# A change to a kernel

A Trainium2 kernel in Tile. Each change is traced through the code before it is run; then its result is given, and at the end why.

## The inputs

From the reference program:

~~~python
D_MODEL = 2048
BATCH = 1
SEQ = 512
DEPTH = 1
HEAD_DIM = 128
N_HEADS = D_MODEL // HEAD_DIM
N_HEADS_A = N_HEADS // 2
N_HEADS_B = N_HEADS - N_HEADS_A
WIDTH_A = N_HEADS_A * HEAD_DIM
WIDTH_B = N_HEADS_B * HEAD_DIM
DIL_CONFIGS = ((128, 1), (512, 4), (2048, 16))
DIL_BLOCK = 128
NSA_KV_GROUPS = 2
NSA_HPG = N_HEADS_B // NSA_KV_GROUPS
KV_WIDTH_B = NSA_KV_GROUPS * HEAD_DIM
CMP_BLOCK = 32
CMP_STRIDE = 16
CMP_HIDDEN = 2 * HEAD_DIM
SEL_BLOCK = 64
SEL_TOP_N = 16
SEL_FORCED_LOCAL = 2
SEL_Q_CHUNK = 64
FORCE_BONUS = 1.0e3
WIN_SIZE = 512
WIN_BLOCK = 128
N_GATES = 3
FFN_HIDDEN = -(-(8 * D_MODEL) // (3 * 256)) * 256
RMS_EPS = 1e-6
NEG_INF = -1e30
COL_SIZES = (WIDTH_A, WIDTH_A, WIDTH_A,
             WIDTH_B,
             KV_WIDTH_B, KV_WIDTH_B,
             KV_WIDTH_B, KV_WIDTH_B,
             KV_WIDTH_B, KV_WIDTH_B,
             N_HEADS_B * N_GATES)
P_IN = sum(COL_SIZES)
kernel_name = "hybrid_dilated_nsa_swiglu_block"
def setup_inputs(seed: int = 0) -> dict:
    key = jax.random.key(seed)
    ks = jax.random.split(key, 20)
    f32 = jnp.float32
    nrm = lambda k, shape, fan_in: jax.random.normal(k, shape, f32) * (fan_in ** -0.5)
    gain = lambda k, shape: 1.0 + 0.02 * jax.random.normal(k, shape, f32)
    return {
        "x": jax.random.normal(ks[0], (BATCH, SEQ, D_MODEL), f32),
        "norm1_g": gain(ks[1], (DEPTH, D_MODEL)),
        "w_in": nrm(ks[2], (DEPTH, D_MODEL, P_IN), D_MODEL),
        "cmp_pe_k": 0.1 * jax.random.normal(ks[3], (DEPTH, CMP_BLOCK, HEAD_DIM), f32),
        "cmp_w1_k": nrm(ks[4], (DEPTH, CMP_BLOCK * HEAD_DIM, CMP_HIDDEN), CMP_BLOCK * HEAD_DIM),
        "cmp_w2_k": nrm(ks[5], (DEPTH, CMP_HIDDEN, HEAD_DIM), CMP_HIDDEN),
        "cmp_pe_v": 0.1 * jax.random.normal(ks[6], (DEPTH, CMP_BLOCK, HEAD_DIM), f32),
        "cmp_w1_v": nrm(ks[7], (DEPTH, CMP_BLOCK * HEAD_DIM, CMP_HIDDEN), CMP_BLOCK * HEAD_DIM),
        "cmp_w2_v": nrm(ks[8], (DEPTH, CMP_HIDDEN, HEAD_DIM), CMP_HIDDEN),
        "grp_norm_a": gain(ks[9], (DEPTH, WIDTH_A)),
        "grp_norm_b": gain(ks[10], (DEPTH, WIDTH_B)),
        "w_out": nrm(ks[11], (DEPTH, WIDTH_A + WIDTH_B, D_MODEL), WIDTH_A + WIDTH_B),
        "norm2_g": gain(ks[12], (DEPTH, D_MODEL)),
        "w_gate": nrm(ks[13], (DEPTH, D_MODEL, FFN_HIDDEN), D_MODEL),
        "w_up": nrm(ks[14], (DEPTH, D_MODEL, FFN_HIDDEN), D_MODEL),
        "w_down": nrm(ks[15], (DEPTH, FFN_HIDDEN, D_MODEL), FFN_HIDDEN),
        "final_g": gain(ks[16], (D_MODEL,)),
    }
def setup_inputs(seed=0):
    import zlib
    import numpy as np
    out = dict(_drawn_inputs(seed))
    spreads = {}
    factors = {'norm1_g': 2.71,
     'cmp_pe_k': 8.0,
     'grp_norm_a': 15.389,
     'grp_norm_b': 15.802,
     'norm2_g': 5.2,
     'final_g': 8.433,
     'cmp_pe_v': 3.109}
    for name, (base, spread) in spreads.items():
        noise = np.random.default_rng([zlib.crc32(name.encode()), seed]).standard_normal(out[name].shape)
        drawn = base * np.exp(spread * noise) if base else spread * noise
        out[name] = __import__('jax').numpy.asarray(drawn.astype(out[name].dtype))
    for name, factor in factors.items():
        out[name] = (out[name] * factor).astype(out[name].dtype)
    return out
~~~

## The kernel

This version passes the check below. Parts that the changes do not touch are left out, as marked.

~~~python
import math
from collections import deque
from contextlib import ExitStack
import numpy as np
import concourse.bass as bass
import concourse.tile as tile
from concourse import mybir
from concourse._compat import with_exitstack
F32 = mybir.dt.float32
F32R = mybir.dt.float32r
AF = mybir.ActivationFunctionType
OP = mybir.AluOpType
S = 512
D = 2048
KB = D // 128
HD = 128
NH = 8
FF = 5632
FB = FF // 128
PH = 4
PAIRS = 20
NCH = PAIRS // PH
FC = 2 * PAIRS
PASS2 = tuple(8 * b + a for a in range(8) for b in range(2))
EPS = 1e-6
BIG = 1e30
TWO = 2
AHEAD = (1, 2)
CLOSE = (1, 2, 3, 4)
OFF_QA, OFF_KA, OFF_VA, OFF_QB = 0, 1024, 2048, 3072
OFF_KC, OFF_VC, OFF_KS, OFF_VS, OFF_KW, OFF_VW, OFF_G = 4096, 4352, 4608, 4864, 5120, 5376, 5632
SM_G1, SM_G2, SM_GF, SM_GA, SM_GB, SM_PK, SM_PV = 0, 16, 32, 48, 56, 64, 96
NSM = 128
NCMP = 31
MH, ML, WH, WL = 32, 32, 16, 16
W1_AFTER = {"ks": (0, 0), "kw": (0, 3), "vs": (4, 3), "vw": (3, 3)}
def plan():
    p = [("c", u) for u in range(8)]
    n = 0
    for name in ("ks", "kw", "vs", "vw"):
        for half in range(2):
            p.append(("in", name, 0, half))
            for _ in range(W1_AFTER[name][half]):
                p.append(("w1", n))
                n += 1
    for j in range(NH):
        if j == 4:
            for name in ("ks", "kw", "vs", "vw"):
                for half in range(2):
                    p.append(("in", name, 1, half))
        for name in ("qb", "qa", "ka", "va"):
            for half in range(2):
                p.append(("in", name, j, half))
    for half in (1, 0):
        p += [("out", nb, half) for nb in (range(KB) if half else PASS2)]
    p += [("quad", f, q) for f in range(FB) for q in range(4)]
    p += [("dq", c, m, q) for c in range(NCH) for m in range(4) for q in range(4)]
    return p
IN_OFF = {"ks": OFF_KS, "kw": OFF_KW, "vs": OFF_VS, "vw": OFF_VW, "qb": OFF_QB, "qa": OFF_QA,
          "ka": OFF_KA, "va": OFF_VA}
@with_exitstack
def block_kernel(ctx: ExitStack, tc: tile.TileContext, xt, wst, wdn, smalls, wg, w2c, bias, ident_in, out):
# ... lines 63 to 66 left out
    base = ctx.enter_context(tc.tile_pool(name="base", bufs=1))
    wp = ctx.enter_context(tc.tile_pool(name="wp", bufs=1))
    ps = ctx.enter_context(tc.tile_pool(name="ps", bufs=1, space=bass.MemoryType.PSUM))
    scp = ctx.enter_context(tc.tile_pool(name="scp", bufs=1, space=bass.MemoryType.DRAM))
    def placed(pool, n, at, **kw):
        return pool.tile([128, n + 64], F32R, **kw)[:, at:at + n]
    sm = base.tile([128, NSM], F32, name="sm")
    ident = base.tile([128, 128], F32, name="ident")
    ones = base.tile([128, 128], F32, name="ones")
    slot = {x: base.tile([128, KB * S + 64], F32R, name="a" + x) for x in "hl"}
    ah = slot["h"][:, MH:MH + KB * S].rearrange("p (a b) -> p a b", b=S)
    al = slot["l"][:, ML:ML + KB * S].rearrange("p (a b) -> p a b", b=S)
    dve.memset(ones, 1.0)
    act.activation(ident[:, :1], ones[:, :1], AF.Copy)
    warm = ps.tile([128, 512], F32, tag="misc", name="warm")
    for _ in range(12):
        pe.matmul(warm[:, :128], ones, ones, start=True, stop=True)
    raws = {}
    state = {"load": 0, "split": 0}
    LA = 4
    free = {"raw": LA, "rawx": 0}
    tag_of = {}
    n_units = next(u for u, d in enumerate(units) if d[0] == "quad")
    loads = [(u, wst[u], None) for u in range(n_units)]
    for u in range(n_units, len(units), 4):
        a11, a21, a22, a12 = (wst[u + q] for q in range(4))
        loads += [((u, "A11"), a11, None), ((u, "Y"), a21, a22), ((u, "A12"), a12, None), ((u, "X"), a21, a11),
                  ((u, "A22"), a22, None)]
    loads += [(("fin", k), wdn[2 * k:2 * k + 2].rearrange("n p c -> p n c"), None) for k in range(KB // 2)]
    pools = {"raw": wp}
    def load_to(n):
        while state["load"] < min(n, len(loads)):
            tag = max(free, key=lambda t: (free[t], t))
            if not free[tag]:
                return
            free[tag] -= 1
            key, src, more = loads[state["load"]]
            t = pools[tag].tile([128, 1024], F32, tag=tag, name="raw", bufs=LA if tag == "raw" else 2)
            if key in (0, 1):
                for k in range(2):
                    c = slice(512 * k, 512 * k + 512)
                    sp.dma_start(t[:, c], src[:, c])
            elif len(src.shape) == 3:
                sp.dma_start(t.rearrange("p (n c) -> p n c", n=2), src)
            else:
                sp.dma_start(t, src)
            if more is not None:
                pool_e.dma_start(t, more, accum_op=OP.add)
            raws[key] = t
            tag_of[key] = tag
            state["load"] += 1
    def release(key):
        del raws[key]
        free[tag_of[key]] += 1
    late = {}
    lag = deque()
    ring = {}
    def wsplit(n, even):
        if n not in ring:
            ring.pop(n - 3, None)
            ring[n] = wp.tile([128, 2048 + 64], F32R, tag="w", name="w", bufs=3)
        at = MH if even else WH
        return ring[n][:, at:at + 1024], ring[n][:, at + 1024:at + 2048]
    class Job:
        def __init__(self, src, n=None, part=None, prep=None, load=None, dst=None, even=False, done=(), width=1024):
            self.src, self.n, self.part, self.prep, self.load, self.dst = src, n, part, prep, load, dst
            self.even, self.done, self.width = even, done, width
        def first(self):
            if self.load:
                self.load()
            if self.dst:
                self.h, self.l = self.dst()
            else:
                self.h, self.l = wsplit(self.n, self.even)
                if self.part is not None:
                    c = slice(512 * self.part, 512 * self.part + 512)
                    self.h, self.l = self.h[:, c], self.l[:, c]
            act.activation(self.h, self.src(), AF.Copy)
        def second(self):
            dve.tensor_tensor(self.l, self.src(), self.h.bitcast(F32), op=OP.subtract)
            for key in self.done:
                release(key)
    def half_of(u, k):
        return lambda: raws[u][:, 512 * k:512 * k + 512]
    jobs = []
    for u, d in enumerate(units[:n_units]):
        for k in range(2):
            jobs.append(Job(half_of(u, k), load=lambda u=u: load_to(u + 1), even=True, done=(u,) if k else ()))
    n_plain = len(jobs)
    k = 2 * units.index(("out", 0, 1))
    jobs[k + 1], jobs[k + 2] = jobs[k + 2], jobs[k + 1]
    for i, j in enumerate(jobs):
        j.n, j.part = i // 2, i % 2
    def split_to(n):
        while state["split"] < min(n + 1, n_plain + 1):
            i = state["split"]
            if i < n_plain:
                jobs[i].first()
            if i:
                jobs[i - 1].second()
            state["split"] += 1
    wide = {}
    turns = {}
    def mm3(o, wh, wl, mh, ml, start, stop):
        pe.matmul(o, wh, mh, start=start, stop=False)
        pe.matmul(o, wh, ml, start=False, stop=False)
        pe.matmul(o, wl, mh, start=False, stop=stop)
    pos = {"half": 0}
    side_hook = [lambda: None]
    def tick():
        i = pos["half"]
        pos["half"] += 1
        if i < n_plain:
            split_to(i + (AHEAD[i] if i < len(AHEAD) else 3))
        for f in turns.pop(i, ()):
            f()
        load_to(i // 2 + LA + (2 if i // 2 + LA + 2 > n_units else 0) if i < n_plain else len(loads))
        while lag and lag[0][0] <= i:
            lag.popleft()[1]()
        return i
    def next_half():
        i = tick()
        j = jobs[i] if i < n_plain else wide[i]
        return j.h, j.l
    def later(n, f):
        i = len(lag)
        while i and lag[i - 1][0] > pos["half"] + n:
            i -= 1
        lag.insert(i, (pos["half"] + n, f))
    def flush():
        while lag:
            lag.popleft()[1]()
    def run_unit(subs):
        for k in range(0, len(subs), 4):
            h, l = next_half()
            for s in range(4):
                o, mh, ml, st, sp_ = subs[k + s]
                mm3(o, h[:, 128 * s:128 * s + 128], l[:, 128 * s:128 * s + 128], mh, ml, st, sp_)
                if s % 2:
                    side_hook[0]()
    class Rsqrt:
        def __init__(self, cols, width, eps=None):
            nt = len(cols)
            p = ps.tile([128, 512], F32, tag="misc", name="prs")
# ... lines 211 to 213 left out
            rs = base.tile([128, 8, 8], F32, tag="rs", name="rs", bufs=2)
            self.rs = rs
            self.v, self.y, self.z = v, y, z = rs[:, 0, :nt], rs[:, 1, :nt], rs[:, 2, :nt]
            if eps is None:
                dve.tensor_scalar(v, p[:, :32 * nt:32], 1.0 / width, EPS, op0=OP.mult, op1=OP.add)
            else:
                dve.scalar_tensor_tensor(v, p[:, :32 * nt:32], 1.0 / width, eps, op0=OP.mult, op1=OP.add)
            act.activation(y, v, AF.Sqrt)
            dve.reciprocal(y, y)
            dve.scalar_tensor_tensor(z, y, -0.5, v, op0=OP.mult, op1=OP.mult)
            dve.tensor_tensor(z, z, y, op=OP.mult)
            dve.scalar_tensor_tensor(y, z, 1.5, y, op0=OP.add, op1=OP.mult)
        def invert(self):
            dve.tensor_tensor(self.z, self.v, self.y, op=OP.mult)
            dve.tensor_scalar(self.v, self.v, EPS, None, op0=OP.mult)
    class Spread:
        def __init__(self, col, on_act=False):
            self.n = col.shape[-1]
            self.r = base.tile([128, 512], F32, tag="r", name="r", bufs=2)
            for t in range(self.n):
                r = self.r[:, 128 * t:128 * t + 128]
                if on_act:
                    act.activation(r, ident, AF.Copy, scale=col[:, t:t + 1])
                else:
                    dve.tensor_scalar(r, ident, col[:, t:t + 1], None, op0=OP.mult)
        def __call__(self, copy=True, tag="misc", bufs=1):
            pb = ps.tile([128, 512], F32, tag=tag, name="prb", bufs=bufs)
            for t in range(self.n):
                c = slice(128 * t, 128 * t + 128)
                pe.matmul(pb[:, c], ones, self.r[:, c], start=True, stop=True)
            if not copy:
                return pb
            act.activation(self.r[:, :128 * self.n], pb[:, :128 * self.n], AF.Copy)
            return self.r
    def tokens(*accs):
        return [[a[:, 128 * t:128 * t + 128] for a in accs] for t in range(accs[0].shape[-1] // 128)]
    def split_act(i, src, gain):
        act.activation(ah[:, i, :], src, AF.Copy, scale=gain)
        dve.scalar_tensor_tensor(al[:, i, :], src, gain, ah[:, i, :].bitcast(F32), op0=OP.mult,
                                 op1=OP.subtract)
    attn = ExitStack()
    ap_ = attn.enter_context(tc.tile_pool(name="attn", bufs=1))
    osb = ap_.tile([128, KB, S], F32, name="osb")
    gates = ap_.tile([128, 4, 32], F32, name="gates")[:, :, :24]
    kc = ap_.tile([128, 64], F32, name="kc")
    acc = ap_.tile([128, 2, S], F32, name="acc")
    cmp_ = ExitStack()
    cp = cmp_.enter_context(tc.tile_pool(name="cmp", bufs=1))
    kvs = cp.tile([128, 2, 2, 16, 2, 2, 32], F32R, name="kvs")
    wgt = cp.tile([128, KB, 24], F32, name="wgt")
    wgs = cp.tile([128, KB, 2, 24], F32R, name="wgs")
# ... lines 265 to 268 left out
    def tmp(name="tmp"):
        return ap_.tile([128, S], F32, tag="tmp", name=name, bufs=3)
    act.dma_start(sm, smalls)
    xc = {}
    def load_x(k):
        t = tmp("xc")
        sp.dma_start(t, xt[k])
        xc[k] = t
# ... lines 277 to 279 left out
    pc = [ps.tile([128, 512], F32, tag=t, name="pc", bufs=2) for t in ("proj", "proj", "sc", "sc")]
    def square(k, x):
        t = acc[:, 0, :] if k == 0 else cp.tile([128, S], F32, tag="ku", name="xsq", bufs=2)
        act.activation(t, x, AF.Square)
        if k:
            dve.tensor_tensor(acc[:, 0, :], acc[:, 0, :], t, op=OP.add)
    for k in range(KB):
        x = xc.pop(k)
        split_act(k, x, sm[:, SM_G1 + k:SM_G1 + k + 1])
        later(0 if k < KB - 1 else -1, lambda k=k, x=x: square(k, x))
        if k + 2 < KB:
            load_x(k + 2)
# ... lines 292 to 298 left out
    dve.tensor_tensor(wgs[:, :, 1, :], wgt, wgs[:, :, 0, :].bitcast(F32), op=OP.subtract)
    split_to(pos["half"] + 4)
    r1 = Rsqrt(tokens(acc[:, 0, :]), D)
    pg = ps.tile([128, 512], F32, tag="o", name="pg")
    for k in range(KB):
        pe.matmul(pg[:48, :], wgs[:, k, :, :], ah[:, k, :], start=(k == 0), stop=False, skip_group_check=True)
        pe.matmul(pg[:24, :], wgs[:, k, 0, :], al[:, k, :], start=False, stop=(k == KB - 1), skip_group_check=True)
        if k == 11:
            r1 = Spread(r1.y)()
    tasks = deque()
    pend = []
    def kv_low():
        if pend:
            l, u, h = pend.pop()
            dve.tensor_tensor(l, u, h.bitcast(F32), op=OP.subtract)
    def kv_part(s, g, v):
        if not v:
            kv_src[0] = tmp()
            dve.tensor_tensor(kv_src[0].rearrange("p (i c) -> p c i", i=16),
# ... lines 318 to 321 left out
        u = cp.tile([128, S], F32, tag="ku", name="ku", bufs=2)
        uv = u.rearrange("p (i c) -> p i c", i=16)
        n = 32 - v
        if v:
            pool_e.memset(uv[:, :, 31:], 0.0)
        dve.tensor_tensor(uv[:, :, :n], tv[:, :, v:], sm[:, c:c + 16, None].to_broadcast([128, 16, n]), op=OP.add)
        h, l = (kvs[:, s, v, :, i, g, :] for i in range(2))
        act.activation(h, uv, AF.Copy)
        kv_low()
        pend.append((l, uv, h))
    kv_src = [None]
    for s in range(2):
        for g in range(2):
            for v in range(2):
                tasks.append(lambda s=s, g=g, v=v: kv_part(s, g, v))
    def task():
        (tasks.popleft() if tasks else kv_low)()
    side_hook[0] = task
    gated = []
    def gates_in():
        gated.append(tmp())
        dve.tensor_tensor(gated[0][:48, :], pg[:48, :], r1[:48, :], op=OP.mult)
    tasks.insert(2, gates_in)
    def gates_out():
        t = gated[0]
        p = ps.tile([128, 4, 128], F32, tag="misc", name="pgt")
        for b in range(4):
            pe.transpose(p[:, b, :48], t[:48, 128 * b:128 * b + 128], ident[:48, :48])
        act.activation(gates, p[:, :, :24], AF.Copy)
        dve.tensor_tensor(gates, gates, p[:, :, 24:48], op=OP.add)
        act.activation(gates, gates, AF.Sigmoid)
    hid = {}
    def w1_unit(n):
        s, i = divmod(n, 8)
        if n == 0:
            hid[0] = ps.tile([128, 512], F32, tag="t", name="phid", bufs=2)
            hid[1] = ps.tile([128, 512], F32, tag="t", name="phid", bufs=2)
# ... lines 359 to 370 left out
    def compressed(s):
        pt = ps.tile([128, 512], F32, tag="misc", name="phidt")
# ... lines 373 to 386 left out
        p2 = ps.tile([128, 512], F32, tag="misc", name="pcmp")
# ... lines 388 to 400 left out
    def in_unit(p, half):
        run_unit([(p, ah[:, 8 * half + k, :], al[:, 8 * half + k, :], half == 0 and k == 0,
                   half == 1 and k == 7) for k in range(8)])
    def kvq(tag):
        return ap_ if tag[1] in "sw" else late["pool"]
    def evac(p, tag, scale=None, keep=False):
        t = tmp()
        if scale is None:
            dve.tensor_tensor(t, p, r1, op=OP.mult)
        else:
            dve.scalar_tensor_tensor(t, p, scale, r1, op0=OP.mult, op1=OP.mult)
        ph, pl = (MH, ML) if tag[0] == "k" else (WH, WL)
        h = placed(kvq(tag), S, ph, tag=tag + "h", name=tag + "h")
        l = placed(kvq(tag), S, pl, tag=tag + "l", name=tag + "l")
        act.activation(h, t, AF.Copy)
        dve.tensor_tensor(l, t, h.bitcast(F32), op=OP.subtract)
        return (h, l, t) if keep else (h, l)
    def evac_v(p):
        t = tmp()
        dve.tensor_tensor(t, p, r1, op=OP.mult)
        return t
    def v_turn(t, tag):
        p = ps.tile([128, 512], F32, tag="misc", name="pv")
        for b in range(4):
            pe.transpose(p[:, 128 * b:128 * b + 128], t[:, 128 * b:128 * b + 128], ident)
        h = placed(kvq(tag), S, WH, tag=tag + "h", name=tag + "h")
        l = placed(kvq(tag), S, WL, tag=tag + "l", name=tag + "l")
        act.activation(h, p, AF.Copy)
        dve.tensor_tensor(l, p, h.bitcast(F32), op=OP.subtract)
        return (h, l)
    SCALE = -1.0 / math.sqrt(HD)
    def load_bias(i):
        b = late["pool"].tile([128, 640], F32, tag="bias", name="bias", bufs=2)
        sp.dma_start(b, bias[i])
        return b
    class Att:
        def __init__(self, kind, q, k, v, bias_t, gate, o, first, last, done=None):
            self.kind, self.q, self.k, self.v, self.bias = kind, q, k, v, bias_t
            self.gate, self.o, self.first, self.last, self.done = gate, o, first, last, done
            self.e = {}
            self.s_steps = [self.cmp_s] if kind == "cmp" else [lambda: self.s([3]), lambda: self.s([2]),
                                                               lambda: self.s([1, 0])]
            self.t_steps = [self.cmp_t, self.cmp_pv] if kind == "cmp" else [
                lambda: self.t([3]), lambda: self.t([2]), lambda: self.t([1, 0]), self.pv]
        def scale_rows(self, e, den, t, guard):
            if guard:
                dve.tensor_scalar(den, den, 1e-30, None, op0=OP.max)
            dve.reciprocal(den, den)
            if self.gate is None:
                dve.tensor_scalar(e, e, den, None, op0=OP.mult)
            else:
                dve.tensor_scalar(e, e, den, gates[:, t, self.gate:self.gate + 1], op0=OP.mult, op1=OP.mult)
        def s(self, tiles):
            p = ps.tile([128, 512], F32, tag="sc", name="psc", bufs=2)
            e = late["pool"].tile([128, 128 * sum(t + 1 for t in tiles)], F32, tag=f"e{tiles[0]}", name="e")
            st = late["pool"].tile([128, 4], F32, tag="st", name="st", bufs=4)
# ... lines 457 to 477 left out
        def t(self, tiles):
            p = ps.tile([128, 512], F32, tag="t", name="pt", bufs=2)
# ... lines 480 to 493 left out
        def pv(self):
            vh, vl = self.v()
            if self.first:
                self.o["p"] = ps.tile([128, 512], F32, tag="o", name="po")
# ... lines 498 to 507 left out
        def cmp_s(self):
            p = ps.tile([128, 512], F32, tag="sc", name="psc", bufs=2)
            e = late["pool"].tile([128, 4, 32], F32, tag="ec", name="ec")
            e3 = late["e3"]
            st = late["pool"].tile([128, 16], F32, tag="stc", name="stc", bufs=2)
            q = self.q[2]
            for t in range(4):
                pe.matmul(p[:, 32 * t:32 * t + 32], q[:, 128 * t:128 * t + 128], self.k, start=True, stop=True)
            for t in range(4):
                dve.tensor_tensor_reduce(e[:, t, :NCMP], p[:, 32 * t:32 * t + NCMP],
                                         self.bias[:, 512 + 32 * t:512 + 32 * t + NCMP], 1.0, 1e29, OP.add,
                                         OP.min, st[:, t:t + 1])
                act.activation(e[:, t, :NCMP], e[:, t, :NCMP], AF.Exp, bias=st[:, t:t + 1], scale=-1.0,
# ... lines 521 to 527 left out
        def cmp_t(self):
            p = ps.tile([128, 512], F32, tag="t", name="pt", bufs=2)
            for t in range(4):
                pe.transpose(p[:96, 128 * t:128 * t + 128], late["e3"][:, t, :, :], ident)
            src = p.rearrange("p (b q) -> p b q", q=128)
            act.activation(et_h[:96, 0:4, :], src[:96], AF.Copy)
            dve.tensor_tensor(et_h[64:96, 0:4, :], src[64:96], et_h[64:96, 0:4, :].bitcast(F32), op=OP.subtract)
        def cmp_pv(self):
            self.o["p"] = ps.tile([128, 512], F32, tag="o", name="po")
            pe.matmul(self.o["p"], self.v(), et_h[:96, 0:4, :], start=True, stop=False)
    queue = deque()
    now = [0]
    cur = {"s": None, "t": None, "ready": deque(), "turn": 0, "late": 0}
    SLACK = 2
    def step():
        now[0] += 1
        for _ in range(2):
            turn = cur["turn"]
            cur["turn"] ^= 1
            if turn == 0:
                if cur["t"] is None and cur["ready"] and cur["ready"][0][0] + SLACK < now[0]:
                    cur["t"] = cur["ready"].popleft()[1]
                    cur["ti"] = 0
                    cur["tat"] = -9
                a = cur["t"]
                if a is not None:
                    is_pv = cur["ti"] == len(a.t_steps) - 1
                    if is_pv and (cur["tat"] + SLACK + cur["late"] > now[0] or (a.v is not None and not a.v.ready())):
                        continue
                    a.t_steps[cur["ti"]]()
                    cur["tat"] = now[0]
                    cur["ti"] += 1
                    if cur["ti"] == len(a.t_steps):
                        cur["t"] = None
                    return True
            else:
                if cur["s"] is None and queue and len(cur["ready"]) == 0:
                    if isinstance(queue[0], Att):
                        cur["s"] = queue.popleft()
                        cur["si"] = 0
                    else:
                        queue.popleft()()
                        return True
                a = cur["s"]
                if a is not None:
                    t = cur["t"]
                    if t is not None and t.kind != "cmp" and a.kind != "cmp" and cur["ti"] <= cur["si"]:
                        continue
                    a.s_steps[cur["si"]]()
                    cur["si"] += 1
                    if cur["si"] == len(a.s_steps):
                        cur["s"] = None
                        cur["ready"].append((now[0], a))
                    return True
        return False
    def idle():
        return not queue and cur["s"] is None and cur["t"] is None and not cur["ready"]
    class V:
        def __init__(self, x=None):
            self.x = x
        def ready(self):
            return self.x is not None
        def __call__(self):
            return self.x
    first_acc = {0: True, 1: True}
    def head_done(i, grp):
        def f(p):
            act.activation(osb[:, i, :], p, AF.Copy)
            a = acc[:, grp, :]
            if first_acc[grp]:
                act.activation(a, p, AF.Square)
                first_acc[grp] = False
            else:
                t = tmp("osq")
                act.activation(t, p, AF.Square)
                pool_e.tensor_tensor(a, a, t, op=OP.add)
        return f
    def proj_block(upto=None):
        return ps.tile([128, 512], F32, tag="proj", name="pp", bufs=2)
    kv = {}
    n1 = 0
    def kv_group(g, w1):
        nonlocal n1
        for name in ("ks", "kw", "vs", "vw"):
            p = proj_block()
            for half in range(2):
                in_unit(p, half)
                if w1:
                    if name == "ks" and half == 0:
                        gates_out()
                    if W1_AFTER[name][half]:
                        while tasks or pend:
                            task()
                    for _ in range(W1_AFTER[name][half]):
# ... lines 622 to 627 left out
            else:
                kv[name] = V()
                t = evac_v(p)
                queue.append(lambda t=t, name=name, v=kv[name]: setattr(v, "x", v_turn(t, name)))
    kv_group(0, True)
    cmp_.close()
    late["pool"] = attn.enter_context(tc.tile_pool(name="attn2", bufs=1))
    et_h = placed(late["pool"], 13 * 128, MH, name="et_h").rearrange("p (a b) -> p a b", b=128)
    et_l = placed(late["pool"], 13 * 128, ML, name="et_l").rearrange("p (a b) -> p a b", b=128)
    late["e3"] = late["pool"].tile([128, 4, 3, 32], F32, name="ecs")
# ... lines 638 to 643 left out
    for j in range(NH):
# ... lines 645 to 650 left out
        for half in range(2):
            in_unit(p, half)
        q = evac(p, "qb", SCALE, True)
        o = {}
        queue.append(Att("cmp", q, kc[:, 32 * g:32 * g + 32],
                         V(et_h[:96, 7 + 3 * g, :]), bb, 3 * j, o, True, False))
        queue.append(Att("sel", q, kv["ks"], kv["vs"], bb, 3 * j + 1, o, False, False))
        queue.append(Att("win", q, kv["kw"], kv["vw"], bb, 3 * j + 2, o, False, True, head_done(8 + j, 1)))
        p = proj_block()
        for half in range(2):
# ... lines 661 to 663 left out
        for half in range(2):
            in_unit(p, half)
        k = evac(p, "ka")
        v = V()
        queue.append(Att("dil", q, k, v, ba, None, {}, True, True, head_done(j, 0)))
        p = proj_block()
        for half in range(2):
            in_unit(p, half)
            if j == NH - 1 and half == 0:
                cur["late"] = 1
                for i in range(8):
                    later(i // 2, lambda i=i: split_act(i, osb[:, 8 + i, :], sm[:, SM_GB + i:SM_GB + i + 1]))
        t = evac_v(p)
        queue.append(lambda t=t, v=v: setattr(v, "x", v_turn(t, "va")))
    ORDER0 = ("P1", "P5", "P2", "P7", "P4", "P6", "P3")
    ORDER = ("P1", "P5", "P6", "P2", "P7", "P3", "P4")
    def at(i, f):
        turns.setdefault(i, []).append(f)
    def quad_jobs(u, order, even):
        def raw(k):
            return lambda: raws[u, k]
        def comb(k):
            def f():
                dve.tensor_tensor(raws[u, "Y"], raws[u, "Y"], raws[u, k], op=OP.add)
                release((u, k))
            return f
        r = {"P1": Job(raw("A11"), even=even), "P5": Job(raw("Y")), "P6": Job(raw("Y"), prep=comb("A11")),
             "P2": Job(raw("A12")), "P7": Job(raw("X"), done=((u, "X"),)),
             "P3": Job(raw("Y"), prep=comb("A12"), done=((u, "Y"),)), "P4": Job(raw("A22"), done=((u, "A22"),))}
        return [r[p] for p in order]
    def kept(nb):
        def f():
            t, n = ("B11", "T1", "B21", "T4", "")[nb // 2 % 5], nb % 2 + (2 if nb > 9 else 0)
            return tuple(slot[t + x][:, WH + 512 * n:WH + 512 * n + 512] for x in "hl")
        return f
    sched = [("g", f, 0) for f in range(FB)] + [("d", c, m) for c in range(NCH) for m in range(4)]
    now_at = n_plain
    for i, (kind, f, m) in enumerate(sched):
        for job in quad_jobs(n_units + 4 * i, ORDER if i else ORDER0, i in (1, 2) or i % 8 == 5):
            job.n = now_at // 2
            wide[now_at] = job
            at(now_at - 4, job.first)
            at(now_at - 3, job.second)
            if job.prep:
                at(now_at - 5, job.prep)
            now_at += 2
    for i in turns:
        if i % 2:
            turns[i].sort(key=lambda f: f.__name__ != "second")
    for nb in range(KB):
        job = wide[now_at] = Job(lambda nb=nb: raws["fin", nb // 2][:, 512 * (nb % 2):512 * (nb % 2) + 512],
                                 dst=kept(nb), done=(("fin", nb // 2),) if nb % 2 else ())
        at(now_at - 4, job.first)
        at(now_at - 3, job.second)
        now_at += 1
    def out_unit(half, tag="proj"):
        p = ps.tile([128, 512], F32, tag=tag, name="pab", bufs=2)
        c = 8 - 8 * half
        run_unit([(p, ah[:, c + k, :], al[:, c + k, :], k == 0, k == 7) for k in range(8)])
        return p
    rest = {}
    def close_attention():
        side_hook[0] = lambda: None
        def norms():
            r = rest["r"] = Rsqrt(tokens(acc[:, 0, :]) + tokens(acc[:, 1, :]), NH * HD)
            r.invert()
        def turn_a():
            rest["a"] = Spread(rest["r"].z[:, :4])
        def turn_q():
            r = rest["r"]
            rest["a"] = rest["a"](False, "o")
            dve.tensor_tensor(r.z[:, 4:], r.y[:, 4:], r.z[:, :4], op=OP.mult)
            rest["q"] = Spread(r.z[:, 4:])
        def close():
            rest["q"] = rest["q"]()
            attn.close()
            ffn = rest["ffn"] = ctx.enter_context(tc.tile_pool(name="ffn", bufs=1))
            for name in ("B11", "T1", "B21", "T4"):
                for x in "hl":
                    slot[name + x] = ffn.tile([128, 2048 + 64], F32R, name=name + x)
                term[name] = tuple(slot[name + x][:, at:at + 2048].rearrange("p (a b) -> p a b", b=256)
                                   for x, at in (("h", MH), ("l", ML)))
            rest["hs"] = ffn.tile([128, KB, S], F32, name="hs")
# ... lines 747 to 750 left out
            for nb, p in pab:
                later(nb // 2, lambda nb=nb, p=p: add_b(nb, p))
        for i in range(8):
            later(i // 2, lambda i=i: split_act(8 + i, osb[:, i, :], sm[:, SM_GA + i:SM_GA + i + 1]))
        for n, f in zip(CLOSE, (norms, turn_a, turn_q, close)):
            later(n, f)
    def last_steps():
        step()
        if idle():
            close_attention()
    def add_b(nb, p):
        h = rest["hs"][:, nb, :]
        dve.tensor_tensor(h, h, rest["a"], op=OP.mult)
        dve.tensor_tensor(p, p, rest["q"], op=OP.mult)
        dve.tensor_tensor(h, h, p, op=OP.add)
    side_hook[0] = last_steps
    term = {}
    pab = []
    first = [ps.tile([128, 512], F32, tag="proj", name="pab", bufs=2) for _ in range(2)]
    run_unit([(first[n], ah[:, 4 * k + s, :], al[:, 4 * k + s, :], k == 0 and s == 0, k == 1 and s == 3)
              for k in range(2) for n in range(2) for s in range(4)])
    pab.extend(enumerate(first))
    for nb in range(2, KB):
        while "hs" not in rest and (nb == 4 and not idle() or nb == 2 and (queue or cur["s"])):
            step()
        p = out_unit(1, ("proj", "sc", "t")[nb // 2 % 3])
        if "hs" in rest:
            later(0, lambda nb=nb, p=p: add_b(nb, p))
        else:
            pab.append((nb, p))
    rab, hs, ffn = rest["r"], rest["hs"], rest["ffn"]
    for i, name in enumerate(("T3", "T2", "B22")):
        term[name] = tuple(a[:, 4 * i:4 * i + 4, :].rearrange("p a (b c) -> p (a b) c", c=256) for a in (ah, al))
    def ft(name="ft"):
        return ffn.tile([128, S], F32, tag="ft", name=name, bufs=2)
    sacc = ft("sacc")
    LO, HI = slice(0, 256), slice(256, 512)
    def gain2(nb):
        return sm[:, SM_G2 + nb:SM_G2 + nb + 1]
    def high(name, n, src, gain=1.0):
        act.activation(term[name][0][:, n, :], src, AF.Copy, scale=gain)
    def low(name, n, src, gain=None):
        h, l = (a[:, n, :] for a in term[name])
        if gain is None:
            dve.tensor_tensor(l, src, h.bitcast(F32), op=OP.subtract)
        else:
            dve.scalar_tensor_tensor(l, src, gain, h.bitcast(F32), op0=OP.mult, op1=OP.subtract)
    def terms(nb):
        h, k, n = hs[:, nb, :], hs[:, nb % 8, :], nb % 8
        g, gk = gain2(nb), gain2(nb % 8)
        sq = ps.tile([128, S], F32, tag="sc", name="sq", bufs=2)
        t = ps.tile([128, S], F32, tag="t", name="tm", bufs=2)
        def stt(o, a, b, op):
            dve.scalar_tensor_tensor(o, a, b, t[:, LO] if op != OP.bypass else t[:, HI], op0=OP.mult, op1=op)
        def sums():
            if nb:
                dve.tensor_tensor(sacc, sacc, sq, op=OP.add)
        def squares():
            act.activation(sq if nb else sacc, h, AF.Square)
        if nb < 8:
            def s1():
                dve.tensor_tensor(t[:, LO], h[:, LO], h[:, HI], op=OP.subtract)
                squares()
                high("B11", n, h[:, LO], g)
                high("T1", n, t[:, LO], g)
            def s2():
                sums()
                low("B11", n, h[:, LO], g)
                low("T1", n, t[:, LO], g)
            return [s1, s2]
        def s1():
            squares()
            act.activation(t[:, LO], k[:, HI], AF.Copy, scale=gk)
            high("B21", n, h[:, LO], g)
        def s2():
            dve.scalar_tensor_tensor(t[:, LO], h[:, HI], g, t[:, LO], op0=OP.mult, op1=OP.subtract)
            sums()
            low("B21", n, h[:, LO], g)
            high("T3", n, t[:, LO])
        def s3():
            dve.scalar_tensor_tensor(t[:, HI], k[:, LO], gk, t[:, LO], op0=OP.mult, op1=OP.add)
            low("T3", n, t[:, LO])
            high("T2", n, t[:, HI], -1.0)
        def s4():
            dve.scalar_tensor_tensor(t[:, LO], h[:, LO], g, t[:, HI], op0=OP.mult, op1=OP.subtract)
            low("T2", n, t[:, HI], -1.0)
            high("T4", n, t[:, LO], -1.0)
        def s5():
            low("T4", n, t[:, LO], -1.0)
        return [s1, s2, s3, s4, s5]
    for i in range(KB):
        nb = PASS2[i]
        p = out_unit(0)
        later(0, lambda nb=nb, p=p: dve.tensor_tensor(hs[:, nb, :], hs[:, nb, :], p, op=OP.add))
        for i, f in enumerate(terms(nb)):
            later(i + 1, f)
    for n in range(8):
        later(4 + n, lambda n=n: high("B22", n, hs[:, 8 + n, HI], gain2(8 + n)))
        later(5 + n, lambda n=n: low("B22", n, hs[:, 8 + n, HI], gain2(8 + n)))
    OPERAND = {"P1": "B11", "P2": "B21", "P3": "B22", "P4": "T4", "P5": "T1", "P6": "T2", "P7": "T3"}
    BANK = {"P1": "E", "P6": "E", "P7": "E", "P4": "E", "P5": "F", "P3": "F", "P2": "G"}
    TAG = {"E": "proj", "F": "sc", "G": "t"}
    BANK0 = {"P1": ("a", "proj"), "P2": ("a", "proj"), "P7": ("P7", "proj"), "P5": ("P5", "o"), "P4": ("P4", "sc"),
             "P6": ("P6", "sc"), "P3": ("P3", "t")}
    st = {}
    def mm(o, wh, wl, mh, ml, start, stop):
        pe.matmul(o, wh, mh, start=start, stop=False, skip_group_check=True)
        pe.matmul(o, wh, ml, start=False, stop=False, skip_group_check=True)
        pe.matmul(o, wl, mh, start=False, stop=stop, skip_group_check=True)
    def product(kind, f, m, name):
        if kind == "g" and not f:
            key, tag = BANK0[name]
        else:
            key = BANK[name]
            tag = TAG[key]
        new = name in ("P1", "P5", "P2") or (key == name)
        if new and not (name == "P2" and key == "a"):
            st[key] = ps.tile([128, 512], F32, tag=tag, name=key, bufs=1 if tag == "o" else 2)
        else:
            new = False
        p = st[key]
        th, tl = term[OPERAND[name]]
        for k in range(2):
            i = tick()
            job = wide[i - k]
            for s in range(4):
                c = slice(512 * k + 128 * s, 512 * k + 128 * s + 128)
                n = 4 * k + s if kind == "g" else 4 * ((f + 1) % 2) + s
                o = p[:, 256 * k:256 * k + 256] if kind == "d" else p[:, :256]
                mm(o, job.h[:, c], job.l[:, c], th[:, n, :], tl[:, n, :], new and k == 0 and s == 0, k == 1 and s == 3)
    def add(o, a, b):
        dve.tensor_tensor(o, a, b, op=OP.add)
    def sub(o, a, b):
        dve.tensor_tensor(o, a, b, op=OP.subtract)
    stage = [a[:, 12:16, :].rearrange("p a b -> p (a b)") for a in (ah, al)]
    scr = [scp.tile([128, 14 * 1024], F32, name=f"scr{c}") for c in range(NCH)]
    def st_high(k, n, src):
        act.activation(stage[0][:, 256 * k:256 * k + 256 * n], src, AF.Copy)
    def st_low(k, n, src):
        c = slice(256 * k, 256 * k + 256 * n)
        dve.tensor_tensor(stage[1][:, c], src, stage[0][:, c].bitcast(F32), op=OP.subtract)
    def stt(o, a, b):
        dve.scalar_tensor_tensor(o, a, -1.0, b, op0=OP.mult, op1=OP.subtract)
    def store(i):
        for x in range(2):
            d = scr[i // PH].rearrange("p (x n s c) -> p x n s c", x=2, n=7, s=PH)[:, x, :, i % PH, :]
            sp.dma_start(d, stage[x][:, :1792].bitcast(F32).rearrange("p (n c) -> p n c", c=256))
    NAMES = ("B11", "T1", "B21", "B22", "T2", "T3", "T4")
    def fetch(c, name, x):
        k = 7 * x + NAMES.index(name)
        n = 4 * ((c + 1) % 2)
        sp.dma_start(term[name][x][:, n:n + 4, :].bitcast(F32), scr[c][:, 1024 * k:1024 * k + 1024].rearrange("p (a b) -> p a b", b=256))
    def pair_terms(f, u):
        def even1():
            st["v"] = ps.tile([128, 512], F32, tag="o", name="v")
            act.activation(st["v"][:, HI], u[:, HI], AF.Copy)
        def even2():
            sub(u[:, HI], u[:, LO], u[:, HI])
            st_high(0, 2, u)
        def even3():
            act.activation(st["v"][:, LO], u[:, HI], AF.Copy)
            st_low(0, 2, u)
        def odd1():
            st_high(2, 2, u)
            v = st["v"]
            sub(v[:, HI], u[:, HI], v[:, HI])
            stt(v[:, LO], v[:, LO], u[:, HI])
        def odd2():
            st_low(2, 2, u)
            v = st["v"]
            st_high(4, 2, v)
            stt(u[:, LO], v[:, LO], u[:, LO])
        def odd3():
            st_high(6, 1, u[:, LO])
            st_low(4, 2, st["v"])
            st_low(6, 1, u[:, LO])
        for i, g in enumerate((odd1, odd2, odd3) if f % 2 else (even1, even2, even3)):
            later(i, g)
        if f % 2:
            later(5, lambda: store(f // 2))
    def hidden(f, u):
        h, l = ah[:, 12 + f % PH, :], al[:, 12 + f % PH, :]
        later(0, lambda: act.activation(h, u, AF.Copy, scale=-1.0))
        later(1, lambda: dve.scalar_tensor_tensor(l, u, -1.0, h.bitcast(F32), op0=OP.mult, op1=OP.subtract))
    def gate(f, name):
        p = {k: st[k] for k in "EFG" if k in st}
        def x(k):
            return p[k][:, :256]
        def g1():
            st["g"] = ft()
            act.activation(st["g"][:, LO], x("E"), AF.Copy)
        def g5():
            st["u"] = ft()
            act.activation(st["u"][:, HI], x("F"), AF.Copy)
        def g6():
            act.activation(st["g"][:, HI], x("E"), AF.Copy)
        def g2():
            add(st["g"][:, LO], st["g"][:, LO], x("G"))
        def g7():
            add(st["u"][:, HI], st["u"][:, HI], x("E"))
        def g3():
            g = st["g"]
            add(g[:, HI], g[:, HI], x("F"))
            dve.tensor_tensor(g, g, st["r2"], op=OP.mult)
            act.activation(g, g, AF.Silu)
            later(0, lambda: dve.tensor_tensor(st["u"][:, HI], st["u"][:, HI], g[:, HI], op=OP.mult))
        def g4():
            dve.tensor_tensor(st["u"][:, LO], x("E"), st["g"][:, LO], op=OP.mult)
        later(0, {"P1": g1, "P5": g5, "P6": g6, "P2": g2, "P7": g7, "P3": g3, "P4": g4}[name])
        if name == "P4":
            later(0, lambda: after_gate(f))
    def after_gate(f):
        (pair_terms if f < FC else hidden)(f, st["u"])
    def gate0(name):
        p = dict(st)
        def x(k):
            return p[k][:, :256]
        def g1():
            st["g"] = ft()
            act.activation(st["g"][:, LO], x("a"), AF.Copy)
        def g6():
            g, u = st["g"], st["u"]
            add(g[:, HI], g[:, LO], x("P6"))
            dve.tensor_tensor(g[:, LO], x("a"), st["r2"][:, LO], op=OP.mult)
            add(u[:, LO], g[:, HI], x("P7"))
            add(u[:, HI], u[:, LO], x("P5"))
            add(u[:, LO], u[:, LO], x("P4"))
            add(g[:, HI], g[:, HI], x("P5"))
        def g3():
            g, u = st["g"], st["u"]
            add(g[:, HI], g[:, HI], x("P3"))
            dve.tensor_tensor(g[:, HI], g[:, HI], st["r2"][:, HI], op=OP.mult)
            act.activation(g, g, AF.Silu)
            later(0, lambda: (dve.tensor_tensor(u, u, g, op=OP.mult), after_gate(0)))
        if name in ("P1", "P6", "P3"):
            later(1 if name == "P6" else 0, {"P1": g1, "P6": g6, "P3": g3}[name])
    def down(m, name):
        p = {k: st[k].rearrange("p (a b) -> p a b", b=256) for k in "EFG" if k in st}
        n1, n2 = slice(2 * m, 2 * m + 2), slice(8 + 2 * m, 10 + 2 * m)
        n, c, op = {"P1": (n1, LO, sub), "P5": (n2, HI, add), "P6": (n1, HI, sub), "P2": (n1, LO, sub),
                    "P7": (n2, HI, add), "P3": (n1, HI, sub), "P4": (n2, LO, add)}[name]
        h = hs[:, n, c]
        later(0, lambda: op(h, h, p[BANK[name]]))
    def scale_in(nb):
        dve.tensor_tensor(hs[:, nb, :], hs[:, nb, :], st["inv"], op=OP.mult)
    for kind, f, m in sched:
        order = ORDER if kind == "d" or f else ORDER0
        for i, name in enumerate(order):
            product(kind, f, m, name)
            if kind == "d":
                down(m, name)
                k = 7 * m + i
                if k % 2 and f + 1 < NCH:
                    later(1, lambda c=f + 1, k=k: fetch(c, OPERAND[ORDER[k // 4]], k // 2 % 2))
            elif f:
                gate(f, name)
                if f <= KB and name == "P2":
                    later(1, lambda nb=f - 1: scale_in(nb))
                if f == FB - 1:
                    for x in range(2):
                        later(x, lambda name=name, x=x: fetch(0, OPERAND[name], x))
            else:
                if name == "P7":
                    r = st["rs2"] = Rsqrt(tokens(sacc), D, rab.v[:, :4])
                    r.invert()
                    dve.tensor_tensor(r.z, r.z, rab.y[:, :4], op=OP.mult)
                    later(1, lambda r=r: st.update(inv=Spread(r.z, True), r2=Spread(r.y)))
                if name == "P6":
                    st["inv"] = st["inv"](False)
                    act.activation(st["rs2"].rs[:, 7, :1], ones[:, :1], AF.Silu)
                    st["r2"] = st["r2"](tag="t", bufs=2)
                    st["u"] = ft()
                gate0(name)
    def last():
# ... lines 1025 to 1030 left out
        def scaled(r, nb, n, th):
            h = hs[:, nb:nb + n, (LO, HI)[th]]
            o = h
            if th:
                if nb % 4 == 0:
                    st["o"] = wp.tile([128, 1024], F32, tag="raw", name="scaled", bufs=LA)
                o = st["o"].rearrange("p (a b) -> p a b", b=256)[:, nb % 4:nb % 4 + n, :]
            dve.tensor_tensor(o, h, r[:, None, :256].to_broadcast([128, n, 256]), op=OP.mult)
            sp.dma_start(out[th, :, nb:nb + n, :], o)
        def square(nb, th):
            c = (LO, HI)[th]
            h = hs[:, nb, c]
            if nb == 0:
                act.activation(sacc[:, c], h, AF.Square)
            else:
                t = sqt[:, (LO, HI)[nb % 2]]
                act.activation(t, h, AF.Square)
                if nb < KB - 1:
                    (dve if nb > 12 else pool_e).tensor_tensor(sacc[:, c], sacc[:, c], t, op=OP.add)
            act.activation(h, h, AF.Copy, scale=sm[:, SM_GF + nb:SM_GF + nb + 1])
        r = None
        for th in range(2):
            c = (LO, HI)[th]
            for nb in range(KB):
                p = ps.tile([128, 512], F32, tag=("proj", "sc", "t")[nb % 3], name="pl", bufs=2)
                if not th:
                    w[nb] = next_half()
                wh, wl = w[nb]
                for i in range(PH):
                    mm3(p[:, :256], wh[:, 128 * i:128 * i + 128], wl[:, 128 * i:128 * i + 128],
                        ah[:, 12 + i, c], al[:, 12 + i, c], i == 0, i == PH - 1)
                if th and nb == 3:
                    r = Rsqrt(tokens(sacc[:, LO], sqt[:, HI]), D, eps[:, :2])
                h = hs[:, nb, c]
                for _ in range((1, 0, 2)[(2, 4).index(nb) + 1 if th and nb in (2, 4) else 0]):
                    if sq:
                        square(*sq.popleft())
                dve.tensor_tensor(h, h, p[:, :256], op=OP.add)
                sq.append((nb, th))
                if th and nb == 4:
                    r = Spread(r.y)
                if th and nb == 5:
                    r = r()
                    todo.extend((r, k, 2, 0) for k in range(0, KB, 2))
# ... lines 1075 to 1082 left out
    flush()
    last()
def _constants():
    ident = np.eye(128, dtype=np.float32)
# ... lines 1087 to 1100 left out
def _layout(a):
# ... lines 1102 to 1106 left out
    w1 = [np.asarray(a[k])[0] for k in ("cmp_w1_k", "cmp_w1_v")]
    wd = w_down.reshape(FB, 128, KB, 128)
    wst = np.empty((len(units), 128, 1024), np.float32)
    def cols(w, c, half):
        return w[1024 * half:1024 * half + 1024, c:c + 128].reshape(8, 128, 128).transpose(1, 0, 2)
# ... lines 1112 to 1140 left out
_OUT = (2, 128, KB, 256)
def kernel(**inputs):
# ... lines 1143 to 1148 left out
    for name, a in laid.items():
        arrays[f"in_{name}_dram"] = a
        args.append(nc.dram_tensor(f"in_{name}_dram", a.shape, mybir.dt.from_np(a.dtype),
                                   kind="ExternalInput").ap())
    args.append(nc.dram_tensor("out_0_dram", _OUT, F32, kind="ExternalOutput").ap())
    with tile.TileContext(nc) as tc:
# ... lines 1155 to 1160 left out
~~~

## The check

Each version is built for the chip and then run in the instruction-level simulator with its race detector on. The run must end, and the outputs must be finite and agree with the reference within bounds. A version can fail by a data race, a semaphore race, a deadlock, NaN or inf, wrong values, a read of memory that it has not written, or a refusal by the build. The simulator fills memory that was never written with NaN and refuses most reads of bytes that still belong to an earlier tile. Tile gives a tile its slot at its first write; tiles of one tag take their slots in the order in which the code first writes them, while other ready work may be reordered; a deadlock over slots is found when the kernel is built.

## Change 1, to the kernel above

~~~diff
--- before.py
+++ after.py
@@ -21,6 +21,7 @@
 PAIRS = 20
 NCH = PAIRS // PH
 FC = 2 * PAIRS
+OWN = (FB - 1, FB)
 PASS2 = tuple(8 * b + a for a in range(8) for b in range(2))
 EPS = 1e-6
 BIG = 1e30
@@ -90,7 +91,7 @@
     loads = [(u, wst[u], None) for u in range(n_units)]
     for u in range(n_units, len(units), 4):
         a11, a21, a22, a12 = (wst[u + q] for q in range(4))
-        loads += [((u, "A11"), a11, None), ((u, "Y"), a21, a22), ((u, "A12"), a12, None), ((u, "X"), a21, a11),
+        loads += [((u, "A11"), a11, None), ((u, "Y"), a21, a22), ((u, "A12"), a12, None), ((u, "X"), a21, None if (u - n_units) // 4 in OWN else a11),
                   ((u, "A22"), a22, None)]
     loads += [(("fin", k), wdn[2 * k:2 * k + 2].rearrange("n p c -> p n c"), None) for k in range(KB // 2)]
     pools = {"raw": wp}
@@ -167,6 +168,7 @@
             state["split"] += 1
     wide = {}
     turns = {}
+    soon = {}
     def mm3(o, wh, wl, mh, ml, start, stop):
         pe.matmul(o, wh, mh, start=start, stop=False)
         pe.matmul(o, wh, ml, start=False, stop=False)
@@ -178,7 +180,7 @@
         pos["half"] += 1
         if i < n_plain:
             split_to(i + (AHEAD[i] if i < len(AHEAD) else 3))
-        for f in turns.pop(i, ()):
+        for f in soon.pop(i, []) + turns.pop(i, []):
             f()
         load_to(i // 2 + LA + (2 if i // 2 + LA + 2 > n_units else 0) if i < n_plain else len(loads))
         while lag and lag[0][0] <= i:
@@ -679,16 +681,17 @@
     ORDER = ("P1", "P5", "P6", "P2", "P7", "P3", "P4")
     def at(i, f):
         turns.setdefault(i, []).append(f)
-    def quad_jobs(u, order, even):
+    def quad_jobs(u, order, even, own):
         def raw(k):
             return lambda: raws[u, k]
-        def comb(k):
+        def comb(k, to="Y", last=True):
             def f():
-                dve.tensor_tensor(raws[u, "Y"], raws[u, "Y"], raws[u, k], op=OP.add)
-                release((u, k))
+                dve.tensor_tensor(raws[u, to], raws[u, to], raws[u, k], op=OP.add)
+                if last:
+                    release((u, k))
             return f
-        r = {"P1": Job(raw("A11"), even=even), "P5": Job(raw("Y")), "P6": Job(raw("Y"), prep=comb("A11")),
-             "P2": Job(raw("A12")), "P7": Job(raw("X"), done=((u, "X"),)),
+        r = {"P1": Job(raw("A11"), even=even), "P5": Job(raw("Y")), "P6": Job(raw("Y"), prep=comb("A11", last=not own)),
+             "P2": Job(raw("A12")), "P7": Job(raw("X"), prep=comb("A11", "X") if own else None, done=((u, "X"),)),
              "P3": Job(raw("Y"), prep=comb("A12"), done=((u, "Y"),)), "P4": Job(raw("A22"), done=((u, "A22"),))}
         return [r[p] for p in order]
     def kept(nb):
@@ -699,7 +702,7 @@
     sched = [("g", f, 0) for f in range(FB)] + [("d", c, m) for c in range(NCH) for m in range(4)]
     now_at = n_plain
     for i, (kind, f, m) in enumerate(sched):
-        for job in quad_jobs(n_units + 4 * i, ORDER if i else ORDER0, i in (1, 2) or i % 8 == 5):
+        for job in quad_jobs(n_units + 4 * i, ORDER if i else ORDER0, i == 2 or i % 4 == 1, i in OWN):
             job.n = now_at // 2
             wide[now_at] = job
             at(now_at - 4, job.first)
@@ -863,6 +866,8 @@
         else:
             key = BANK[name]
             tag = TAG[key]
+            if kind == "g" and f == 1:
+                tag = {"E": "t", "G": "proj"}.get(key, tag)
         new = name in ("P1", "P5", "P2") or (key == name)
         if new and not (name == "P2" and key == "a"):
             st[key] = ps.tile([128, 512], F32, tag=tag, name=key, bufs=1 if tag == "o" else 2)
@@ -956,7 +961,10 @@
             later(0, lambda: dve.tensor_tensor(st["u"][:, HI], st["u"][:, HI], g[:, HI], op=OP.mult))
         def g4():
             dve.tensor_tensor(st["u"][:, LO], x("E"), st["g"][:, LO], op=OP.mult)
-        later(0, {"P1": g1, "P5": g5, "P6": g6, "P2": g2, "P7": g7, "P3": g3, "P4": g4}[name])
+        if name in ("P1", "P5", "P6"):
+            soon.setdefault(pos["half"], []).append({"P1": g1, "P5": g5, "P6": g6}[name])
+        else:
+            later(0, {"P2": g2, "P7": g7, "P3": g3, "P4": g4}[name])
         if name == "P4":
             later(0, lambda: after_gate(f))
     def after_gate(f):
@@ -1000,8 +1008,13 @@
             if kind == "d":
                 down(m, name)
                 k = 7 * m + i
-                if k % 2 and f + 1 < NCH:
-                    later(1, lambda c=f + 1, k=k: fetch(c, OPERAND[ORDER[k // 4]], k // 2 % 2))
+                if f + 1 < NCH:
+                    if f:
+                        due = [k // 2] if k % 2 else []
+                    else:
+                        due = [n for n in range(14) if k == 7 + n * 3 // 2]
+                    for n in due:
+                        later(1, lambda c=f + 1, n=n: fetch(c, OPERAND[ORDER[n // 2]], n % 2))
             elif f:
                 gate(f, name)
                 if f <= KB and name == "P2":
~~~

### Trace

1. The diff, hunk by hunk.
 - `OWN = (43, 44)`: a constant, since FB = 44.
 - `loads`: for those two quads, X is loaded as a21 only, without the accumulating DMA (tags raw/rawx).
 - `soon = {}`: a new dictionary keyed by tick.
 - `tick`: runs `soon` before `turns`.
 - `quad_jobs`: for own quads, P7 gets a prep that adds A11 to X, and A11 is released there.
 - `even`: now `i == 2 or i % 4 == 1`; this is the start column in the "w" tiles.
 - `product`: for gate f = 1, E moves to tag "t" and G to "proj" (PSUM).
 - `gate`: g1, g5, g6 go through `soon`, touching tag "ft" and banks E and F.
 - Fetches: for the first down chunk they are bunched at k = 7..26 (DRAM scr[1] into `term`).

2. Own quads, values. `(u - n_units) // 4` equals i of `sched`, as jobs use `n_units + 4 * i`; both sides select i = 43 and 44. `comb("A11", "X")` makes X = a21 + a11 on VectorE, which the accumulate DMA made before. Both operands are F32 tiles in SBUF at partition 0, which is legal.

3. Own quads, order. Let T be the quad's first tick; ORDER puts P6 at T+4, P2 at T+6, P7 at T+8. P6 prep is at T-1 and reads A11 without release. P7 prep is at T+3, first at T+4, second at T+5, which releases X. At odd ticks the sort puts `second` ahead of preps: at T+3, P2's second reads A12, then X is changed; nothing read X earlier. P1's second read A11 at T-3. A11 is released once, at T+3.

4. Does holding A11 four ticks longer leave a later `raws[...]` missing? There are six slots (4 raw, 2 rawx). The previous quad's releases end at T-5, so by T-4 the slots hold A11, Y, A12, X, A22 and the next A11. The next Y loads at T+3 instead of T-1 and is needed at T+12. Next A12 and X load at T+5 (needed T+16, T+17), A22 at T+7. Every new tile is taken only after a release in its tag, whose last reader is already traced. Closed by `if not free[tag]: return`.

5. `soon.pop(i, []) + turns.pop(i, [])`: `at` stores lists, so the sum is a list. Each key is `pos["half"]` after the product, the very next tick, so no entry is missed; the last gate unit's P6 entry still falls at P2's first tick.

6. `even`: `wsplit` gives 32 or 16 as start; 32 + 2048 = 2080 of 2112 columns. Each wide job has its own n (now_at rises by 2 from the even `n_plain`), so h and l come from one call. The start only shifts columns, and matmuls use `job.h`, `job.l`. Closed.

7. PSUM tags. In f = 0, "t" gets the r2 spread bank and then P3; "proj" gets a and P7; "sc" gets P4 and P6. For f = 1, E takes the r2 bank, whose only reader is the copy inside `Spread.__call__`. G takes a's bank at T1+6, after g6 of `gate0` read it at T0+13. For f = 2, E (proj) takes P7's bank and G (t) takes P3's, read by g3 at T1. P6, P7, P4 are not `new` and reuse `st["E"]`; `gate` reads by key. Each group still starts with start=True on a fresh bank, so stale written-bits are cleared, as the Trainium skill's PSUM page requires. Two banks per tag suffice.

8. The moved gate steps, ordinary unit f ≥ 2, start T. The previous unit's g4 and `after_gate` run at T; its odd/even steps run at T+1, T+2, T+3. g1 at T+2 takes the "ft" slot of the old g, last read at T. g5 at T+4 takes that of the old u, last read at T+3. g6 at T+6 copies E before P2; P7 writes E only at T+8. g1 copies E at T+2, before P6 adds at T+4. g2 (T+8), g7 (T+10), g3 (T+12) follow. Values are unchanged.

9. Unit f = 1 differs. gate0's g3 runs at T1; its inner lambda, with `after_gate(0)`, at T1+1 with pos = T1+2. So even1 is T1+2, even2 T1+3, even3 T1+4. g5 of f = 1 has key T1+4 and now runs before even3, where `later(0, ...)` had placed it after. Does the new u overwrite the old u before even3 reads it?

10. "ft" has two slots: sacc, g0, u0, g1, u1 are written in that order. u1 needs u0's slot, and u0's release depends on all its readers, even3's `act.activation(st["v"][:, LO], u[:, HI], ...)` and `st_low(0, 2, u)` included. So the write of u1 waits and cannot corrupt u0: no race and no wrong value.

11. Does that wait close a cycle? even3 needs even2's u0 and stage[0], and v, first written in even1 in tag "o" after P5's bank, read by gate0's g6. None depends on g5, on the new u or on a bank g5 frees. g5 has no slot until u0 is released, while even3 is ready work on ScalarE and VectorE and may go ahead. Between g5 and even3 come the turns of T1+4, independent of u1; even if P7's split waited, even3 needs none of it. The next "ft" write is g of f = 2, after u1. No cycle.

12. g1 of f = 1 at T1+2: g0's last read is `u*g` at T1+1. Closed. At T1+2 g1 precedes even1, and their tiles differ.

13. Fetches. 7 + n*3//2 for n = 0..13 gives 7, 8, 10, 11, 13, 14, 16, 17, 19, 20, 22, 23, 25, 26, each within 0..27, so all fourteen parts are fetched once. The old odd k mapped to n = k//2 with ORDER[k//4] and k//2 % 2, equal to ORDER[n//2], n % 2. Chunk 1 goes to blocks 0..3, while chunk 0's products read 4..7. Gate products, the earlier readers of 0..3, are traced before. The last fetch, after k = 26 with `later(1)`, runs in k = 27's second tick, ahead of chunk 1's first matmul. scr[1] was stored for pairs 4..7 around f = 9..15, and Tile orders the DRAM tile's accesses.

14. Names: `for n in due` rebinds n in the outer function; the printed closures bind their own n, and the lambda takes `n=n`. Part of `last` is left out; `last` runs after the loop, and no `soon` entry is pending then.

15. Weighing: no fault was followed to a failure. The riskiest access is g5 in f = 1, traced ahead of even3's reads of the old u. It closes because a slot is given at the first write only after all readers of the old tile, and even3 depends on nothing of g5's. The remaining doubt is a build-time slot deadlock there. The forecast is a pass.

Verdict before the run: it passes the check (chance of passing: 80 in 100).

### Result

The version deadlocked.

~~~text
DeadlockException: Deadlock detected!
Tile raw_7512 (needed by I-7513, InstDMACopy from kernel.py::113) is waiting for a slot of tag 'rawx' of pool 'ffn' (bufs=2); all of that tag's slots are held by raw_7228, raw_7267.
Tile ft_7492 (needed by I-7493, InstActivation from kernel.py::949) is waiting for a slot of tag 'ft' (without tag= or offset=, a tile's tag is its name) of pool 'ffn' (bufs=2); all of that tag's slots are held by ft_7386, ft_7459.
If the tiles on a line above must be live at the same time, raise bufs= for their tag or give some of them another tag.
  line 1167, in kernel: with tile.TileContext(nc) as tc:
~~~

## Trying a fix

The message names `ft_7492`, whose first write is the activation at line 949; counting back from the `gate` hunk makes that `g5`. Its slots are held by `ft_7386` and `ft_7459`, which the numbering gives as the u of unit 0 and the g of unit 1. In unit 1 the `soon` entry runs `g5` at T1+4 before that tick's `even3`, which still reads the old u on ScalarE and VectorE. Step 11 let `even3`'s activation pass the waiting `g5`; the build did not find that way out. Likely the P7 split, also traced after `g5`, stalls too, so `raw_7512` waits on `raw_7228` and `raw_7267`. The `soon` line with P5 set this off. One repair is to trace unit 1's u after `even3`; later units already do, at T+4 against T+3.

~~~diff
--- before.py
+++ after.py
@@ -962,8 +962,8 @@
         def g4():
             dve.tensor_tensor(st["u"][:, LO], x("E"), st["g"][:, LO], op=OP.mult)
-        if name in ("P1", "P5", "P6"):
+        if name in ("P1", "P6") or name == "P5" and f > 1:
             soon.setdefault(pos["half"], []).append({"P1": g1, "P5": g5, "P6": g6}[name])
         else:
-            later(0, {"P2": g2, "P7": g7, "P3": g3, "P4": g4}[name])
+            later(0, {"P5": g5, "P2": g2, "P7": g7, "P3": g3, "P4": g4}[name])
         if name == "P4":
             later(0, lambda: after_gate(f))
~~~

In unit 1 `g5` again enters `lag` at T1+4 behind `even3`, so every reader of the old u is traced before the new u's first write. `g7` uses the new u only at T1+10 and P3 writes F from T1+10. Slot counts do not change. Later units keep their early copies, whose old tiles are last read one tick or more before. The remaining risk is a hidden fault in the swapped PSUM tags or the own quads; both traced clean. Chance of passing: 88 in 100.

The patched version passed the check.

The pass confirms that putting (1, "P5") back in the lag queue removes the deadlock; no run shows which edge closed the cycle, and the patched version was not run on a chip. The patch cures the fault for the check with no order beyond the earlier kernel's. It gives up one early F copy. The own quads, bank swap and bunched fetches passed together; no run tested one alone.

## Why change 1 failed

A tile gets its slot at its first write, and that write waits while both "ft" slots are held. The rule comes from the check's own terms and from `bufs=2` in `def ft`. A wait of this kind is safe if the last readers of the old tile are traced first.

Before the change, insertion order protected these lines. `later(0, ...)` gave unit 1's `g5` the key T1+4, and `lag` placed it behind `even3`, which had been queued earlier with the same key.

On a chip. The build stops while the instructions are being ordered, so no program exists and nothing reaches a chip.

The trace in hindsight. Step 11 went wrong. Steps 9 and 10 had the place: `g5` ahead of `even3`, with u1 waiting for u0's slot. Step 11 closed it with "even3 is ready work on ScalarE and VectorE and may go ahead", which counts on a reordering that the build did not make. `g5` and the first half of `even3` are both `act.activation`, and "No cycle" left out that engine's order, the likely missing edge.

Step 15 repeats the closure, though it names the slot deadlock as the remaining doubt. The tick counts of steps 3, 4, 7, 9 and 13 hold on recount.

To carry over. When a change moves a tile's first write earlier, list the last readers of the tile whose slot it takes; if one of them is now traced later on the same engine, do not count on reordering to save it. Check the first units separately, since here only f = 1 had its predecessor's steps one tick later.
